# A change to a kernel

A Trainium2 kernel in Tile. Each change is traced through the code before it is run; then its result is given, and at the end why.

## The inputs

From the reference program:

~~~python
D_MODEL = 1024
BATCH = 1
SEQ = 2048
DEPTH = 1
D_MIX = 2 * D_MODEL
D_ATT = D_MIX // 2
ATT_HEAD_DIM = 64
ATT_HEADS = D_ATT // ATT_HEAD_DIM
ATT_STEPS = 128
DILATIONS = (1, 4, 16)
D_SSM = D_MIX - D_ATT
SSM_HEAD_DIM = 64
SSM_HEADS = D_SSM // SSM_HEAD_DIM
SSM_GROUPS = 2
SSM_STATE = 128
CONV_WIDTH = 4
CHUNK = 128
D_CONV = D_SSM + 2 * SSM_GROUPS * SSM_STATE
D_IN_PROJ = 4 * D_ATT + D_SSM + D_CONV + SSM_HEADS
SPLITS = (D_ATT, 2 * D_ATT, 3 * D_ATT, 4 * D_ATT, 4 * D_ATT + D_SSM, 4 * D_ATT + D_SSM + D_CONV)
NORM_EPS = 1e-5
kernel_name = 'hybrid_dilated_attn_ssd_block'
_drawn_inputs = setup_inputs
def setup_inputs(seed: int = 0) -> dict:
    key = jax.random.key(seed)
    ks = jax.random.split(key, 14)
    beta = (8.0 * DEPTH) ** -0.25
    f32 = jnp.float32
    x = jax.random.normal(ks[0], (BATCH, SEQ, D_MODEL), f32)
    col_scale = np.ones((D_IN_PROJ,), np.float32)
    col_scale[2 * D_ATT:3 * D_ATT] = beta
    col_scale[4 * D_ATT + D_SSM:4 * D_ATT + 2 * D_SSM] = beta
    w_in = jax.random.normal(ks[1], (DEPTH, D_MODEL, D_IN_PROJ), f32) * (D_MODEL ** -0.5) * jnp.asarray(col_scale)
    conv_w = jax.random.normal(ks[2], (DEPTH, CONV_WIDTH, D_CONV), f32) * (CONV_WIDTH ** -0.5)
    conv_b = 0.02 * jax.random.normal(ks[3], (DEPTH, D_CONV), f32)
    dt0 = jnp.exp(jax.random.uniform(ks[4], (DEPTH, SSM_HEADS), f32, math.log(1e-3), math.log(1e-1)))
    dt_bias = dt0 + jnp.log(-jnp.expm1(-dt0))
    a_log = jnp.log(jax.random.uniform(ks[5], (DEPTH, SSM_HEADS), f32, 1.0, 16.0))
    d_skip = 1.0 + 0.1 * jax.random.normal(ks[6], (DEPTH, SSM_HEADS), f32)
    att_norm_g = 1.0 + 0.1 * jax.random.normal(ks[7], (DEPTH, D_ATT), f32)
    ssm_norm_g = 1.0 + 0.1 * jax.random.normal(ks[8], (DEPTH, D_SSM), f32)
    w_out = jax.random.normal(ks[9], (DEPTH, D_MIX, D_MODEL), f32) * (D_MIX ** -0.5) * beta
    ln_g = 1.0 + 0.1 * jax.random.normal(ks[10], (DEPTH, D_MODEL), f32)
    ln_b = 0.02 * jax.random.normal(ks[11], (DEPTH, D_MODEL), f32)
    return {'x': x, 'w_in': w_in, 'conv_w': conv_w, 'conv_b': conv_b, 'dt_bias': dt_bias,
            'a_log': a_log, 'd_skip': d_skip, 'att_norm_g': att_norm_g, 'ssm_norm_g': ssm_norm_g,
            'w_out': w_out, 'ln_g': ln_g, 'ln_b': ln_b}
def setup_inputs(seed=0):
    import zlib
    import numpy as np
    out = dict(_drawn_inputs(seed))
    spreads = {}
    factors = {'conv_b': 3.806, 'ln_b': 2.849, 'd_skip': 2.683}
    for name, (base, spread) in spreads.items():
        noise = np.random.default_rng([zlib.crc32(name.encode()), seed]).standard_normal(out[name].shape)
        drawn = base * np.exp(spread * noise) if base else spread * noise
        out[name] = __import__('jax').numpy.asarray(drawn.astype(out[name].dtype))
    for name, factor in factors.items():
        out[name] = (out[name] * factor).astype(out[name].dtype)
    return out
~~~

## The kernel

This version passes the check below. Parts that the changes do not touch are left out, as marked.

~~~python
from contextlib import ExitStack
import numpy as np
import concourse.bass as bass
import concourse.tile as tile
from concourse import mybir
from concourse._compat import with_exitstack
F32 = mybir.dt.float32
F32R = mybir.dt.float32r
AF = mybir.ActivationFunctionType
OP = mybir.AluOpType
PSUM = bass.MemoryType.PSUM
DRAM = bass.MemoryType.DRAM
S = 2048
D = 1024
NR = 16
NJ = 128
# ... lines 17 to 22 left out
def hybrid_layer(ctx, tc, xT, xc, w52, wv, convw, convb, dtb, alog, dskp, gcol, wout,
                 lng, lnb, tabs, cst, out):
    nc = tc.nc
    def dap(t, off, ap):
        return bass.AP(tensor=t.tensor, offset=t.offset + off, ap=ap)
    ORDER = [*range(8, 16), *range(8)]
    consts = ctx.enter_context(tc.tile_pool(name="consts", bufs=1))
    dram = ctx.enter_context(tc.tile_pool(name="scr", bufs=1, space=DRAM))
    def dtile(name, shape):
        return dram.tile(shape, F32, name=name, tag=name)
    d_qh = [dtile(f"d_qh{i}", [128, S]) for i in range(8)]
    d_ql = [dtile(f"d_ql{i}", [128, S]) for i in range(8)]
# ... lines 35 to 41 stand in the diff
    d_T = {(p, n): dtile(f"d_T{p}{n}", [2, 128, 4, 512]) for p in range(2)
           for n in ("B11", "B21", "B22", "T1", "T2", "T3", "T4")}
    d_cu = [dtile(f"d_cu{i}", [128, 2, 512]) for i in range(12)]
    d_bc = [dtile(f"d_bc{g}", [128, 16, 2, 128]) for g in range(2)]
    d_cs = dtile("d_cs", [256, 128])
    d_us = [dtile(f"d_us{g}", [16, 128, 4, 128]) for g in range(2)]
    d_uh = [dtile(f"d_uh{g}", [4, 128, 2, 4, 128]) for g in range(2)]
# ... lines 49 to 57 left out
    gc = consts.tile([128, 16], F32, name="gc")
    def evac(i, o, a):
        if i % 2:
# ... lines 61 to 77 stand in the diff
            xh, xl = [[None, None] for k in range(8)], [[None, None] for k in range(8)]
            for i in range(2):
                for k in range(8):
                    xh[k][i] = xp.tile([128, 1024], F32R, name=f"xh{k}_{i}")
                    xl[k][i] = xp.tile([128, 1024], F32R, name=f"xl{k}_{i}")
            vw = {}
            COLS = ((0, 256), (256, 256), (512, 256), (768, 272))
# ... lines 85 to 91 stand in the diff
                vw[k] = (vh, vl)
            def v_mm(ps, pc, r, k):
                s = slice(r % 8 * NJ, r % 8 * NJ + NJ)
                h, l = xh[k][r // 8][:, s], xl[k][r // 8][:, s]
                ps = ps[:, 0:COLS[pc][1]]
# ... lines 97 to 101 left out
            def v_out(ps, pc, r):
                c0, w = COLS[pc][0], 256
                if pc == 3:
                    nc.vector.tensor_copy(dtj[:, 16 * r:16 * r + 16], ps[:, w:w + 16])
                r4, s4 = r // 4, r % 4
                if s4 == 0:
# ... lines 108 to 119 stand in the diff
                    nc.sync.dma_start(st[:, s], xT[k * 128:(k + 1) * 128, i * 1024:(i + 1) * 1024][:, s])
# ... lines 121 to 152 stand in the diff
                        if pc == 0:
                            load_x(k, i)
                        for r in range(8):
                            v_mm(pst[r], pc, 8 * i + r, k)
                    for r in range(8):
                        v_out(pst[r], pc, 8 * i + r)
                if pc == 0:
                    nc.sync.dma_start(ident, cst[:, 0:128])
                    nc.sync.dma_start(tri, cst[:, 128:256])
                    nc.sync.dma_start(cw, convw)
                    nc.sync.dma_start(cb, convb)
# ... lines 164 to 171 stand in the diff
        tp = c1.enter_context(tc.tile_pool(name="tp", bufs=1, reuse_waits="tile"))
        ev = c1.enter_context(tc.tile_pool(name="ev", bufs=6, reuse_waits="tile"))
        def token_side(p):
            T = []
            def step(nm):
                def f():
                    T.append([tp.tile([128, 4, 512], F32R, name=f"T{nm}{x}") for x in "hl"])
                    for a, t in enumerate(T[-1]):
                        nc.gpsimd.dma_start(t.rearrange("p k t -> p (k t)"),
# ... lines 181 to 212 stand in the diff
                    nc.tensor.matmul(ps, w[:, 0, k], th[:, k], start=start and k == 0, stop=False,
                                     skip_group_check=not start)
                    nc.tensor.matmul(ps, w[:, 0, k], tl[:, k], start=False, stop=False,
# ... lines 216 to 250 stand in the diff
                s = 512 * (2 * p + q)
                nc.sync.dma_start(d_za[i + ci][:, s:s + 512], e)
            return f
        def fin_qk(p, i, scale):
            dh, dl = (d_kh, d_kl) if scale == 1.0 else (d_qh, d_ql)
            def f(ci, q, e):
                hi = ev.tile([128, 512], F32R, name="ev")
                nc.scalar.activation(hi, e, AF.Copy, scale=scale)
                nc.vector.scalar_tensor_tensor(e, e, scale, hi.bitcast(F32), op0=OP.mult, op1=OP.subtract)
                s = slice(512 * (2 * p + q), 512 * (2 * p + q) + 512)
                nc.sync.dma_start(dh[i + ci][:, s], hi.bitcast(F32))
                nc.sync.dma_start(dl[i + ci][:, s], e)
            return f
        def fin_zs(p, i):
            t = cp.tile([128, 16, 2, 8, 8], F32, name="ez", bufs=1)
            def f(ci, q, e):
                nc.scalar.activation(t[:, :, ci, 4 * q:4 * q + 4].rearrange("p n r j -> p r n j"),
                                     e.rearrange("p (r n j) -> p r n j", r=4, j=8), AF.Silu)
                if (ci, q) == (1, 0):
                    nc.sync.dma_start(dap(d_zs[i // 4], 256 * p + i % 4 * 64,
                                          [[512, 128], [128 * 512, 16], [1, 128]]),
                                      t.rearrange("p n c r j -> p n (c r j)"))
            return f
        def fin_u(i):
            def f(ci, q, e):
                nc.sync.dma_start(d_cu[i + ci][:, q], e)
            return f
        def conv_tiles(i):
            U = []
            for ci in range(2):
                u = cp.tile([128, 19, NJ], F32, name="U", bufs=2)
                for tb in range(2):
                    nc.sync.dma_start(u[:, 3 + tb:19:4, :],
                                      d_cu[i + ci][:, tb].rearrange("p (s j) -> p s j", j=NJ))
                nc.sync.dma_start(u[:, 0, 1:NJ], d_cu[i + ci][:, 1, 3 * NJ:4 * NJ - 1])
                nc.gpsimd.memset(u[:, 0:3, 0:1], 0.0)
                U.append(u)
            return U
        def conv_fin(i, U):
# ... lines 290 to 320 stand in the diff
            nc.sync.dma_start(al, alog)
            bb = lambda a: a[:, None, :].to_broadcast([128, 16, 16])
            v3 = lambda a: a.rearrange("p (n h) -> p n h", h=16)
# ... lines 324 to 329 stand in the diff
            nc.scalar.activation(u, u, AF.Exp, scale=-1.0)
            z = dp.tile([128, 16, 16], F32, name="z")
            nc.vector.tensor_scalar(z, u, 2.0, None, op0=OP.add)
            nc.vector.reciprocal(z, z)
            nc.vector.tensor_tensor(z, z, u, op=OP.mult)
            z2 = dp.tile([128, 16, 16], F32, name="z2")
# ... lines 336 to 338 left out
            for m in (13, 11, 9, 7, 5, 3, 1):
                nc.vector.tensor_tensor(h, h, z2, op=OP.mult)
                nc.vector.tensor_scalar(h, h, 2.0 / m, None, op0=OP.add)
            nc.vector.tensor_tensor(h, h, z, op=OP.mult)
            nc.vector.tensor_scalar(xr, xr, 0.0, None, op0=OP.max)
            nc.vector.tensor_tensor(dts, xr, h, op=OP.add)
            nc.scalar.activation(al, al, AF.Exp)
# ... lines 346 to 351 stand in the diff
            nc.tensor.matmul(pc[:, 256:512], ones, a2, start=True, stop=True)
            nc.vector.tensor_copy(cs, v3(pc[:, 0:256]))
# ... lines 354 to 359 stand in the diff
                                    cs.rearrange("p n h -> p (n h)")[:, i * 128:(i + 1) * 128], ident)
# ... lines 361 to 452 stand in the diff
                    nc.sync.dma_start(d_uh[g][n][:, p], v4(t.bitcast(F32)))
        conv, zs = [("c", i) for i in range(0, 12, 2)], [("s", i) for i in range(0, 8, 2)]
        rest = []
        for i in range(0, 8, 2):
            rest += [("q", i), ("k", i), ("z", i)]
        one_ = [x for i in range(4) for x in (conv[i], zs[i])]
        jobs = [(0, x) for x in one_ + conv[4:]]
# ... lines 460 to 520 stand in the diff
        stp = c2.enter_context(tc.tile_pool(name="stp", bufs=2, side="right", reuse_waits="tile"))
        cm_ = c2.enter_context(tc.tile_pool(name="cm", bufs=1, side="right", reuse_waits="tile"))
        psN = c2.enter_context(tc.tile_pool(name="psN", bufs=2, space=PSUM, reuse_waits="tile"))
        io = c2.enter_context(tc.tile_pool(name="io", bufs=1, reuse_waits="tile"))
        psS = c2.enter_context(tc.tile_pool(name="psS", bufs=4, space=PSUM, reuse_waits="tile"))
        psT = c2.enter_context(tc.tile_pool(name="psT", bufs=2, space=PSUM, reuse_waits="tile"))
        f2 = lambda a: a.rearrange("p r j -> p (r j)")
        f4 = lambda a: a.rearrange("p a b j -> p (a b j)")
        def load_pair(pr):
            A = {"pr": pr, "num": [], "tab": {}, "v": {}, "q": {0: []}, "k": []}
            A["st"] = stp.tile([128, 192], F32, name="st")
            return A
        def load_qk(A):
            pr = A["pr"]
            for x, src, to in (("qh", d_qh, A["q"][0]), ("kh", d_kh, A["k"]),
                               ("ql", d_ql, A["q"][0]), ("kl", d_kl, A["k"])):
                t = (io if x[0] == "q" else qk[pr % 2]).tile([128, NR, NJ], F32R, name=x, bufs=1)
                nc.gpsimd.dma_start(f2(t), src[pr])
                to.append(t)
        def load_dil(A, d):
            pr = A["pr"]
            tb = A["tab"][d] = io.tile([128, 2, (128, 256, 256)[d]], F32, name=f"tb{d}", bufs=1)
# ... lines 543 to 549 stand in the diff
                c = kh * 16 + blk
            elif d == 1:
# ... lines 552 to 554 left out
            return A["st"][:, c:c + 1]
# ... lines 556 to 569 left out
        def first(d, qd, b):
            return d == 0 or qd == 0 and (d == 1 or b == 0)
        def scores(A, d, qd, half):
            P = io.tile([128, 2, 2, 256], F32, name="P", bufs=3)
            tab = A["tab"][d]
            sp = [psS.tile([128, 512], F32, name="S") for h in range(2)]
# ... lines 576 to 595 left out
            for h in range(2):
                for b in range(2):
# ... lines 598 to 600 left out
                    c0 = 256 * b
# ... lines 602 to 612 left out
        def transposes(d, qd, half, P):
            pts = {}
            for which in (0, 1):
# ... lines 616 to 618 left out
                tp = psT.tile([128, 2, 2, 128], F32, name="T")
# ... lines 620 to 626 left out
        def values(A, d, qd, half, pts):
            if half == 0:
                if qd == 0:
                    A["num"].append(cm_.tile([128, NR, NJ], F32, name="num", bufs=6))
                A["N"] = psN.tile([128, 512], F32, name="N")
            nm, num, v = A["N"], A["num"][d], A["v"][d]
# ... lines 633 to 651 left out
        def statistics(A, part):
            pr, st, dst = A["pr"], A["st"], d_st[A["pr"]]
# ... lines 654 to 670 left out
        def weights(A, part):
            m_, s_ = A["cm"][:, :, 0], A["cm"][:, :, 1]
            if part == 0:
                mm = A["mm"] = cm_.tile([128, 32], F32, name="mm")
# ... lines 675 to 679 left out
            mm = A["mm"]
# ... lines 681 to 686 left out
        def combine(A, d):
            pr = A["pr"]
            last = pr == 7
# ... lines 690 to 692 left out
            acc = A.get("acc")
            if d < 3:
# ... lines 695 to 699 left out
                if d == 2 and last:
                    for i in range(4):
                        u7.append(io.tile([128, 2, 2, 128], F32, name="PT", bufs=4).rearrange("p a b t -> p (a b) t"))
# ... lines 703 to 718 left out
        W, SP, u7, free, os_ = {}, {}, [], [], []
        def big(name, dt=F32R):
            pool, n = ring[name]
            return f2(pool.tile([128, NR, NJ], dt, name=name.split("_")[0], bufs=n))
# ... lines 723 to 743 left out
        def split(n, br, cs=slice(0, 8)):
# ... lines 745 to 760 left out
        raw, sr = {}, {}
# ... lines 762 to 820 left out
        TA = 2
        E = mybir.EngineType
        with tc.manual_schedule(engines={E.PE, E.DVE, E.Activation, E.Pool}):
# ... lines 824 to 879 left out
            small = stp.tile([128, 192], F32, name="st")
# ... lines 881 to 931 left out
        steps = qpos[:, None] - kpos[None, :]
# ... lines 933 to 951 left out
    A = {}
# ... lines 953 to 970 left out
def kernel(**inputs):
# ... lines 972 to 975 left out
    args = [nc.dram_tensor(n, a.shape, mybir.dt.from_np(a.dtype), kind="ExternalInput").ap()
            for n, a in arrays.items()]
    args.append(nc.dram_tensor("out_0_dram", (S, D), F32, kind="ExternalOutput").ap())
# ... lines 979 to 983 left out
~~~

## The check

Each version is built for the chip and then run in the instruction-level simulator with its race detector on. The run must end, and the outputs must be finite and agree with the reference within bounds. A version can fail by a data race, a semaphore race, a deadlock, NaN or inf, wrong values, a read of memory that it has not written, or a refusal by the build. The simulator fills memory that was never written with NaN and refuses most reads of bytes that still belong to an earlier tile. Tile gives a tile its slot at its first write; tiles of one tag take their slots in the order in which the code first writes them, while other ready work may be reordered; a deadlock over slots is found when the kernel is built.

## Change 1, to the kernel above

~~~diff
--- before.py
+++ after.py
@@ -35,7 +35,8 @@
     d_kh = [dtile(f"d_kh{i}", [128, S]) for i in range(8)]
     d_kl = [dtile(f"d_kl{i}", [128, S]) for i in range(8)]
     d_za = [dtile(f"d_za{i}", [128, S]) for i in range(8)]
-    d_v = [dtile(f"d_v{d}", [16, 128, D]) for d in range(3)]
+    d_v = dtile("d_v", [S, D])
+    d_wc = dtile("d_wc", [12, 7, 128, 1024])
     d_dt = dtile("d_dt", [128, 16, 16])
     d_xs = [dtile(f"d_xs{g}", [16, 128, 4, 128]) for g in range(2)]
     d_zs = [dtile(f"d_zs{g}", [16, 128, 2, 4, 64]) for g in range(2)]
@@ -61,17 +62,30 @@
             nc.vector.tensor_copy(o, a)
         else:
             nc.scalar.copy(o, a)
-    LEFT = ("B11", "B21", "T2", "T1", "T3", "B22", "T4")
+    LEFT = ("B11", "T1", "B21", "T2", "B22", "T4", "T3")
     with ExitStack() as c1:
         sm = c1.enter_context(tc.tile_pool(name="sm", bufs=1))
-        pp = c1.enter_context(tc.tile_pool(name="pp", bufs=4, space=PSUM))
-        ss = c1.enter_context(tc.tile_pool(name="ss", bufs=4, space=PSUM))
+        pp = c1.enter_context(tc.tile_pool(name="pp", bufs=5, space=PSUM))
+        ss = c1.enter_context(tc.tile_pool(name="ss", bufs=3, space=PSUM))
         tri = sm.tile([128, 128], F32, name="tri")
-        ones = sm.tile([128, 128], F32, name="ones")
-        nc.gpsimd.memset(ones, 1.0)
         cw = sm.tile([128, 12, 4], F32, name="cw")
         cb = sm.tile([128, 12], F32, name="cb")
         dsk = sm.tile([128, 8], F32, name="dsk")
+        def sums_load(pool, p, k):
+            r = [pool.tile([128, 1024], F32, name="st", bufs=4 if p == 0 else 2) for _ in range(2)]
+            for h in range(2):
+                kk = k + 4 * h
+                nc.sync.dma_start(r[h], xT[kk * 128:(kk + 1) * 128, p * 1024:(p + 1) * 1024])
+            return r
+        def sums_part(pool, p, k, r, c):
+            b11, b12, b21, b22 = r[0][:, 0:512], r[0][:, 512:1024], r[1][:, 0:512], r[1][:, 512:1024]
+            nm, o, a, b = (("T1", b11, b12, b11), ("T3", b12, b22, b12), ("T2", b22, b22, b11),
+                           ("T4", b21, b22, b21))[c]
+            nc.vector.tensor_tensor(o, a, b, op=OP.subtract)
+            t = pool.tile([128, 2, 512], F32R, name="to", bufs=6 if p == 0 else 1)
+            nc.scalar.copy(t[:, 0], o)
+            nc.vector.tensor_tensor(t[:, 1], o, t[:, 0].bitcast(F32), op=OP.subtract)
+            nc.sync.dma_start(dap(d_T[p, nm], k * 512, [[2048, 128], [128 * 2048, 2], [1, 512]]), t.bitcast(F32))
         with tc.tile_pool(name="ts", bufs=1, reuse_waits="tile") as ts, \
                 tc.tile_pool(name="xp", bufs=1, reuse_waits="tile") as xp, \
                 tc.tile_pool(name="vp", bufs=1, side="right", reuse_waits="tile") as vp:
@@ -85,7 +99,7 @@
             def load_v(pc, k):
                 c0, w = COLS[pc]
                 vh, vl = [vp.tile([128, 272], F32R, name=f"v{p}{k}")[:, 0:w] for p in "hl"]
-                raw = vp.tile([128, 272], F32, name="vraw", bufs=2)[:, 0:w]
+                raw = vp.tile([128, 272], F32, name="vraw", bufs=5)[:, 0:w]
                 nc.sync.dma_start(raw, wv[:, k, c0:c0 + w])
                 nc.scalar.copy(vh, raw)
                 nc.gpsimd.tensor_tensor(vl, raw, vh.bitcast(F32), op=OP.subtract)
@@ -108,12 +122,8 @@
                     vts[0] = vp.tile([128, 4, 256], F32, name="vt", bufs=2)
                 vt = vts[0]
                 evac(r, vt[:, s4, :], ps[:, 0:w])
-                nc.sync.dma_start(dap(d_v[2], r * 8 * D + c0, [[128 * D, 16], [D, 8], [1, w]]), vt[:, s4, :])
                 if s4 == 3:
-                    nc.sync.dma_start(dap(d_v[0], r4 * 4 * 128 * D + c0, [[D, 128], [128 * D, 4], [1, w]]), vt)
-                    for n in range(4):
-                        nc.sync.dma_start(dap(d_v[1], (4 * n + r4) * 128 * D + c0, [[D, 32], [32 * D, 4], [1, w]]),
-                                          vt[32 * n:32 * n + 32])
+                    nc.sync.dma_start(dap(d_v, r4 * 4 * 128 * D + c0, [[D, 128], [128 * D, 4], [1, w]]), vt)
             def load_x(k, i):
                 st = ts.tile([128, 1024], F32, name="st", bufs=4)
                 for s in [slice(0, 512), slice(512, 1024)] if k == i == 0 else [slice(0, 1024)]:
@@ -121,32 +131,15 @@
                     nc.scalar.copy(xh[k][i][:, s], st[:, s])
                     nc.vector.tensor_tensor(xl[k][i][:, s], st[:, s], xh[k][i].bitcast(F32)[:, s],
                                             op=OP.subtract)
-            def sums(p, k):
-                r = [ts.tile([128, 1024], F32, name="st", bufs=4) for _ in range(2)]
-                for h in range(2):
-                    kk = k + 4 * h
-                    nc.sync.dma_start(r[h], xT[kk * 128:(kk + 1) * 128, p * 1024:(p + 1) * 1024])
-                b11, b12, b21, b22 = r[0][:, 0:512], r[0][:, 512:1024], r[1][:, 0:512], r[1][:, 512:1024]
-                sub = lambda o, a, b: nc.vector.tensor_tensor(o, a, b, op=OP.subtract)
-                sub(b11, b12, b11)
-                sub(b12, b22, b12)
-                sub(b22, b22, b11)
-                sub(b21, b22, b21)
-                for t, names in zip(r, (("T1", "T3"), ("T4", "T2"))):
-                    h = ts.tile([128, 1024], F32R, name="tp", bufs=6)
-                    l = ts.tile([128, 1024], F32R, name="tp", bufs=6)
-                    nc.scalar.copy(h, t)
-                    nc.vector.tensor_tensor(l, t, h.bitcast(F32), op=OP.subtract)
-                    for a, x in enumerate((h, l)):
-                        for c, nm in enumerate(names):
-                            nc.sync.dma_start(d_T[p, nm][a][:, k], x.bitcast(F32)[:, 512 * c:512 * c + 512])
-                for nm, kk, s in (("B11", k, 0), ("B21", k + 4, 0), ("B22", k + 4, 512)):
-                    for a, x in enumerate((xh, xl)):
-                        nc.sync.dma_start(d_T[p, nm][a][:, k], x[kk][p].bitcast(F32)[:, s:s + 512])
+            def quarters(p):
+                for k in range(4):
+                    for nm, kk, s in (("B11", k, 0), ("B21", k + 4, 0), ("B22", k + 4, 512)):
+                        for a, x in enumerate((xh, xl)):
+                            nc.sync.dma_start(d_T[p, nm][a][:, k], x[kk][p].bitcast(F32)[:, s:s + 512])
             for pc in range(4):
                 for i in range(2):
-                    pst = [pp.tile([128, 512], F32, name="pp") for _ in range(4)]
-                    pst += [ss.tile([128, 512], F32, name="ss") for _ in range(4)]
+                    pst = [pp.tile([128, 512], F32, name="pp") for _ in range(5)]
+                    pst += [ss.tile([128, 512], F32, name="ss") for _ in range(3)]
                     for k in range(8):
                         if i == 0:
                             load_v(pc, k)
@@ -164,8 +157,12 @@
                     nc.sync.dma_start(dsk, dskp)
                     nc.sync.dma_start(gc, gcol)
                 if pc < 2:
-                    for k in range(4):
-                        sums(pc, k)
+                    for k in (2 * pc, 2 * pc + 1):
+                        r = sums_load(ts, 0, k)
+                        for c in range(4):
+                            sums_part(ts, 0, k, r, c)
+                if pc in (1, 2):
+                    quarters(pc - 1)
             nc.sync.dma_start(d_dt.rearrange("j r h -> j (r h)"), dtj)
         wp = c1.enter_context(tc.tile_pool(name="wp", bufs=7, reuse_waits="tile"))
         wr = c1.enter_context(tc.tile_pool(name="wr", bufs=7, reuse_waits="tile"))
@@ -181,32 +178,49 @@
                                             d_T[p, nm][a].rearrange("p k t -> p (k t)"))
                 return f
             return T, [step(nm) for nm in LEFT]
-        def column_side(ct0, ct1):
-            W, q = [], []
-            for ct in (ct0, ct1):
-                for h in range(2):
-                    t = wr.tile([128, 4, 128], F32, name="wr")
-                    nc.sync.dma_start(t, w52[ct][:, 4 * h:4 * h + 4, :])
-                    q.append(t)
-            a11, a12, a21, a22 = q
-            s1 = wr.tile([128, 4, 128], F32, name="wr")
-            tt = lambda o, a, b, op=OP.subtract: nc.vector.tensor_tensor(o, a, b, op=op)
-            def two(src):
+        def column_load(ct0, ct1):
+            q = {nm: wr.tile([128, 4, 128], F32, name="wr") for nm in ("S1", "A11", "A12", "A22", "A21")}
+            for nm, ct, h in (("A21", ct1, 0), ("A22", ct1, 1), ("A11", ct0, 0), ("A12", ct0, 1)):
+                nc.sync.dma_start(q[nm], w52[ct][:, 4 * h:4 * h + 4, :])
+            return q
+        def column_side(q, save=None):
+            W = []
+            tt = lambda o, a, b, op=OP.subtract: nc.vector.tensor_tensor(q[o], q[a], q[b], op=op)
+            def two(nm):
                 t = wp.tile([128, 2, 4, 128], F32R, name="w")
-                nc.scalar.copy(t[:, 0], src)
-                nc.gpsimd.tensor_tensor(t[:, 1], src, t[:, 0].bitcast(F32), op=OP.subtract)
+                nc.scalar.copy(t[:, 0], q[nm])
+                nc.gpsimd.tensor_tensor(t[:, 1], q[nm], t[:, 0].bitcast(F32), op=OP.subtract)
+                if save is not None:
+                    nc.sync.dma_start(d_wc[save, len(W)], t.bitcast(F32).rearrange("p a k c -> p (a k c)"))
                 W.append(t)
             def first():
-                tt(s1, a21, a22, OP.add)
-                tt(a21, a11, a21)
-                two(a11)
+                tt("S1", "A21", "A22", OP.add)
+                two("A11")
+                tt("A21", "A11", "A21")
             def second():
-                two(a12)
-                tt(a11, s1, a11)
-                tt(a12, a12, a11)
-            return W, [first, second] + [lambda t=t: two(t) for t in (a11, s1, a21, a12, a22)]
-        def products(W, T, fin, after, to=None):
-            after = list(after)
+                two("S1")
+            def third():
+                tt("A11", "S1", "A11")
+                two("A12")
+            def fourth():
+                two("A11")
+                tt("A12", "A12", "A11")
+            return W, [first, second, third, fourth] + [lambda nm=nm: two(nm) for nm in ("A12", "A22", "A21")]
+        def column_reload(u):
+            W = []
+            def two():
+                t = wp.tile([128, 2, 4, 128], F32R, name="w")
+                nc.gpsimd.dma_start(t.rearrange("p a k c -> p (a k c)"), d_wc[u, len(W)])
+                W.append(t)
+            return W, [two] * 7
+        later, count = {}, [0]
+        def after(n, f):
+            later.setdefault(count[0] + n, []).append(f)
+        def flush():
+            while later.get(count[0]):
+                later[count[0]].pop(0)()
+            count[0] += 1
+        def products(W, T, fin, to=None):
             def mm(ps, i, start=True):
                 w, (th, tl) = W[i], T[i]
                 for k in range(4):
@@ -216,35 +230,40 @@
                                      skip_group_check=not start)
                     nc.tensor.matmul(ps, w[:, 1, k], th[:, k], start=False, stop=(k == 3),
                                      skip_group_check=not start)
-                for f in after[i]:
-                    f()
             def keep(ps):
                 e = ev.tile([128, 512], F32, name="ev")
                 nc.scalar.copy(e, ps)
                 return e
-            def put(ci, q, a, b, e, op=OP.add):
+            def put(ci, q, a, e, op=OP.add):
                 if to:
                     v = lambda x: x.rearrange("p (s j) -> p s j", j=NJ)
-                    nc.vector.tensor_tensor(to(ci, q), v(a), v(b), op=op)
+                    nc.vector.tensor_tensor(to(ci, q), v(a), v(e), op=op)
                 else:
-                    nc.vector.tensor_tensor(e, a, b, op=op)
-                fin(ci, q, e)
-            pa, pb, pc, pd = [pp.tile([128, 512], F32, name="pp") for _ in range(4)]
+                    nc.vector.tensor_tensor(e, a, e, op=op)
+                after(1, lambda: fin(ci, q, e))
+            pa, pd, pc, pb = [pp.tile([128, 512], F32, name="pp") for _ in range(4)]
             mm(pa, 0)
             p1 = keep(pa)
-            mm(pb, 1)
-            put(0, 0, p1, pb, p1)
-            mm(pa, 2, False)
+            flush()
+            mm(pc, 1)
+            p5 = keep(pc)
+            flush()
+            mm(pb, 2)
+            put(0, 0, pb, p1)
+            flush()
+            mm(pa, 3, False)
             u2 = keep(pa)
-            mm(pc, 3)
-            p5 = keep(pc)
-            mm(pa, 4, False)
-            u3 = keep(pa)
-            put(1, 1, u3, p5, p5)
-            mm(pc, 5, False)
-            put(0, 1, u2, pc, u2)
-            mm(pd, 6)
-            put(1, 0, u3, pd, u3, OP.subtract)
+            flush()
+            mm(pc, 4, False)
+            put(0, 1, pc, u2)
+            flush()
+            mm(pd, 5)
+            p4 = keep(pd)
+            flush()
+            mm(pa, 6, False)
+            put(1, 1, pa, p5)
+            put(1, 0, pa, p4, OP.subtract)
+            flush()
         def fin_z(p, i):
             def f(ci, q, e):
                 nc.scalar.activation(e, e, AF.Silu)
@@ -290,31 +309,38 @@
             def f(ci, q, e):
                 nc.vector.tensor_copy(U[ci][:, 1 + q, 1:NJ], U[ci][:, 17 + q, 0:NJ - 1])
                 if (ci, q) in ((1, 0), (0, 1)):
-                    conv_out(U[ci], i + ci)
+                    for n, g in enumerate(conv_steps(U[ci], i + ci)):
+                        after(n, g)
             return f
-        def conv_out(U, i):
-            acc = cp.tile([128, NR, NJ], F32, name="acc", bufs=1)
-            nc.vector.tensor_scalar(acc, U[:, 0:16, :], cw[:, i, 0:1], None, op0=OP.mult)
-            for j in range(1, 4):
-                nc.vector.scalar_tensor_tensor(acc, U[:, j:j + 16, :], cw[:, i, j:j + 1], acc,
-                                               op0=OP.mult, op1=OP.add)
-            o = U[:, 0:16, :].rearrange("p s j -> p (s j)").rearrange("p (n r j) -> p n r j", r=NR, j=8)
-            for b in range(4):
-                nc.scalar.activation(o.rearrange("p n (b s) j -> p b s n j", b=4)[:, b],
-                                     acc.rearrange("p (s b) (n j) -> p b s n j", b=4, j=8)[:, b],
-                                     AF.Silu, bias=cb[:, i:i + 1])
-            o2 = o.rearrange("p n r j -> p n (r j)")
-            if i < 8:
-                t = d_xs[i // 4]
-                nc.sync.dma_start(dap(t, (i % 4) * 128, [[512, 128], [128 * 512, 16], [1, 128]]), o2)
-            else:
-                t = d_bc[i % 2]
-                nc.sync.dma_start(dap(t, ((i - 8) // 2) * 128, [[4096, 128], [256, 16], [1, 128]]), o2)
+        def conv_steps(U, i):
+            acc = []
+            def first():
+                acc.append(cp.tile([128, NR, NJ], F32, name="acc", bufs=1))
+                nc.scalar.activation(acc[0], U[:, 0:16, :], AF.Copy, scale=cw[:, i, 0:1])
+            def tap(j):
+                return lambda: nc.vector.scalar_tensor_tensor(acc[0], U[:, j:j + 16, :], cw[:, i, j:j + 1], acc[0],
+                                                              op0=OP.mult, op1=OP.add)
+            def last():
+                o = U[:, 0:16, :].rearrange("p s j -> p (s j)").rearrange("p (n r j) -> p n r j", r=NR, j=8)
+                for b in range(4):
+                    nc.scalar.activation(o.rearrange("p n (b s) j -> p b s n j", b=4)[:, b],
+                                         acc[0].rearrange("p (s b) (n j) -> p b s n j", b=4, j=8)[:, b],
+                                         AF.Silu, bias=cb[:, i:i + 1])
+                o2 = o.rearrange("p n r j -> p n (r j)")
+                if i < 8:
+                    t = d_xs[i // 4]
+                    nc.sync.dma_start(dap(t, (i % 4) * 128, [[512, 128], [128 * 512, 16], [1, 128]]), o2)
+                else:
+                    t = d_bc[i % 2]
+                    nc.sync.dma_start(dap(t, ((i - 8) // 2) * 128, [[4096, 128], [256, 16], [1, 128]]), o2)
+            return [first, tap(1), tap(2), tap(3), last]
         dts = sm.tile([128, 16, 16], F32, name="dts")
         cs = sm.tile([128, 16, 16], F32, name="cs")
         een = sm.tile([128, 16, 16], F32, name="een")
         dec = sm.tile([128, 16, 16], F32, name="dec")
         def decays(dp):
+            ones = dp.tile([128, 128], F32, name="ones")
+            nc.gpsimd.memset(ones, 1.0)
             dtbt = dp.tile([128, 16], F32, name="dtbt")
             nc.sync.dma_start(dtbt, dtb)
             al = dp.tile([128, 16], F32, name="al")
@@ -324,6 +350,7 @@
             xr = dp.tile([128, 16, 16], F32, name="xr")
             for r in range(NR):
                 nc.sync.dma_start(xr[8 * r:8 * r + 8], dap(d_dt, r * 16, [[256, 8], [2048, 16], [1, 16]]))
+            yield
             nc.vector.tensor_tensor(xr, xr, bb(dtbt), op=OP.add)
             u = dp.tile([128, 16, 16], F32, name="u")
             nc.scalar.activation(u, xr, AF.Abs)
@@ -346,6 +373,7 @@
             nc.vector.tensor_scalar(al, al, -1.0, None, op0=OP.mult)
             adt = dp.tile([128, 16, 16], F32, name="adt")
             nc.vector.tensor_tensor(adt, dts, bb(al), op=OP.mult)
+            yield
             pc = ss.tile([128, 512], F32, name="ss")
             a2 = adt.rearrange("p n h -> p (n h)")
             nc.tensor.matmul(pc[:, 0:256], tri, a2, start=True, stop=True)
@@ -354,6 +382,7 @@
             nc.vector.tensor_tensor(een, v3(pc[:, 256:512]), cs, op=OP.subtract)
             nc.scalar.activation(een, een, AF.Exp)
             nc.scalar.activation(dec, v3(pc[:, 256:512]), AF.Exp)
+            yield
             pt2 = ss.tile([128, 512], F32, name="ss")
             for i in range(2):
                 nc.tensor.transpose(pt2[:, i * 128:(i + 1) * 128],
@@ -361,92 +390,107 @@
             cst2 = dp.tile([128, 2, 128], F32, name="cst2")
             nc.vector.tensor_copy(cst2, pt2[:, 0:256].rearrange("p (i l) -> p i l", l=128))
             nc.sync.dma_start(dap(d_cs, 0, [[128, 128], [128 * 128, 2], [1, 128]]), cst2)
-        def split_w(e):
+        def split_w(e, hf):
             g = gc[:, e:e + 1]
-            for hf in range(2):
-                s = slice(hf * 512, hf * 512 + 512)
-                raw = cp.tile([128, 512], F32, name="woraw", bufs=2)
-                nc.sync.dma_start(raw, wout[e * 128:(e + 1) * 128, s])
+            s = slice(hf * 512, hf * 512 + 512)
+            raw = cp.tile([128, 512], F32, name="woraw", bufs=2)
+            nc.sync.dma_start(raw, wout[e * 128:(e + 1) * 128, s])
+            def f():
                 t = cp.tile([128, 2, 512], F32R, name="wot", bufs=2)
                 nc.scalar.activation(t[:, 0], raw, AF.Copy, scale=g)
                 nc.vector.scalar_tensor_tensor(t[:, 1], raw, g, t[:, 0].bitcast(F32), op0=OP.mult,
                                                op1=OP.subtract)
                 nc.sync.dma_start(d_wo[e][:, :, s], t.bitcast(F32))
-        def ssd(n, g):
-            xs = sd.tile([128, 4, 128], F32, name="xs", bufs=2)
+            after(2, f)
+        b64 = lambda a, n, g: a[:, n, 8 * g:8 * g + 8][:, :, None].to_broadcast([128, 8, 64])
+        h64 = lambda a: a.rearrange("p (h e) -> p h e", e=64)
+        v4 = lambda a: a.rearrange("p (c l) -> p c l", l=128)
+        def ssd_load(n, g):
+            A = dict(n=n, g=g)
+            A["csb"] = csb = sd.tile([128, 8, 128], F32, name="csb", bufs=1)
+            A["xs"] = xs = sd.tile([128, 4, 128], F32, name="xs", bufs=2)
             nc.sync.dma_start(xs, d_xs[g][n])
-            bc = sd.tile([128, 2, 128], F32, name="bc", bufs=2)
+            A["bc"] = bc = sd.tile([128, 2, 128], F32, name="bc", bufs=2)
             nc.sync.dma_start(bc, d_bc[g][:, n])
-            csb = sd.tile([128, 8, 128], F32, name="csb", bufs=1)
             nc.sync.dma_start(csb, dap(d_cs, (n * 16 + g * 8) * 128, [[0, 128], [128, 8], [1, 128]]))
-            zt = sd.tile([128, 2, 4, 64], F32, name="zt", bufs=1)
-            nc.sync.dma_start(zt, d_zs[g][n])
-            hs = slice(8 * g, 8 * g + 8)
-            b64 = lambda a: a[:, n, hs][:, :, None].to_broadcast([128, 8, 64])
-            h64 = lambda a: a.rearrange("p (h e) -> p h e", e=64)
+            return A
+        def ssd1(A):
+            n, g, xs, bc, csb = [A[k] for k in ("n", "g", "xs", "bc", "csb")]
             px = ss.tile([128, 512], F32, name="ss")
             for c in range(4):
                 nc.tensor.transpose(px[:, c * 128:(c + 1) * 128], xs[:, c, :], ident)
-            xdt = sd.tile([128, 512], F32, name="xdt")
-            nc.vector.tensor_tensor(h64(xdt), h64(px), b64(dts), op=OP.mult)
-            pb = ss.tile([128, 512], F32, name="ss")
+            A["xdt"] = xdt = sd.tile([128, 512], F32, name="xdt")
+            nc.vector.tensor_tensor(h64(xdt), h64(px), b64(dts, n, g), op=OP.mult)
+            A["pb"] = pb = ss.tile([128, 512], F32, name="ss")
             nc.tensor.transpose(pb[:, 0:128], bc[:, 0, :], ident)
             nc.tensor.matmul(pb[:, 128:256], bc[:, 0, :], bc[:, 1, :], start=True, stop=True)
-            cbm = sd.tile([128, 128], F32, name="cbm")
-            nc.vector.tensor_tensor(cbm, pb[:, 128:256], tri, op=OP.mult)
+            nc.vector.tensor_tensor(pb[:, 256:384], pb[:, 128:256], tri, op=OP.mult)
             if n < 15:
-                bs = [sd.tile([128, 128], F32R, name=f"bs{p}") for p in "hl"]
+                A["bs"] = bs = [sd.tile([128, 128], F32R, name=f"bs{p}", bufs=2) for p in "hl"]
                 nc.scalar.copy(bs[0], pb[:, 0:128])
                 nc.vector.tensor_tensor(bs[1], pb[:, 0:128], bs[0].bitcast(F32), op=OP.subtract)
-                xde = sd.tile([128, 512], F32, name="xde")
-                nc.gpsimd.tensor_tensor(h64(xde), h64(xdt), b64(een), op=OP.mult)
-                xds = [sd.tile([128, 512], F32R, name=f"xde{p}") for p in "hl"]
-                nc.scalar.copy(xds[0], xde)
-                nc.gpsimd.tensor_tensor(xds[1], xde, xds[0].bitcast(F32), op=OP.subtract)
-            e2 = sd.tile([128, 4, 128], F32, name="e2")
+                A["xde"] = xde = sd.tile([128, 512], F32, name="xde")
+                nc.gpsimd.tensor_tensor(h64(xde), h64(xdt), b64(een, n, g), op=OP.mult)
+            A["mt"] = mt = sd.tile([128, 8, 128], F32, name="mt")
+            for h in range(8):
+                nc.scalar.activation(mt[:, h, :], csb[:, h, :], AF.Relu, scale=-1.0,
+                                     bias=cs[:, n, 8 * g + h:8 * g + h + 1])
+        def ssd2(A):
+            n, g, csb, mt, pb = [A[k] for k in ("n", "g", "csb", "mt", "pb")]
+            nc.scalar.activation(mt, mt, AF.Exp, scale=-1.0)
+            nc.vector.tensor_tensor(mt, mt, pb[:, 256:384][:, None, :].to_broadcast([128, 8, 128]), op=OP.mult)
+            if n < 15:
+                A["xds"] = xds = [sd.tile([128, 512], F32R, name=f"xde{p}") for p in "hl"]
+                nc.scalar.copy(xds[0], A["xde"])
+                nc.gpsimd.tensor_tensor(xds[1], A["xde"], xds[0].bitcast(F32), op=OP.subtract)
             if n:
+                A["e2"] = e2 = sd.tile([128, 4, 128], F32, name="e2")
                 ce = csb.rearrange("p (q a) l -> p q a l", a=2)
                 for a in range(2):
                     nc.scalar.activation(e2[64 * a:64 * a + 64], ce[64 * a:64 * a + 64, :, a, :], AF.Exp)
-            mt = sd.tile([128, 8, 128], F32, name="mt", bufs=1)
-            for h in range(8):
-                nc.vector.tensor_scalar(mt[:, h, :], csb[:, h, :], cs[:, n, 8 * g + h:8 * g + h + 1],
-                                        0.0, op0=OP.subtract, op1=OP.min)
-            nc.scalar.activation(mt, mt, AF.Exp)
-            nc.vector.tensor_tensor(mt, mt, cbm[:, None, :].to_broadcast([128, 8, 128]), op=OP.mult)
+        def ssd3(A):
+            g = A["g"]
+            A["xd"] = xd = sd.tile([128, 4, 128], F32, name="xd")
+            for c in range(4):
+                nc.scalar.activation(xd[:, c], A["xs"][:, c], AF.Copy, scale=dsk[:, 4 * g + c:4 * g + c + 1])
+            A["zt"] = zt = sd.tile([128, 2, 4, 64], F32, name="zt", bufs=1)
+            nc.sync.dma_start(zt, d_zs[g][A["n"]])
+        def ssd4(A):
+            n, g, xdt, mt, xd = [A[k] for k in ("n", "g", "xdt", "mt", "xd")]
+            if n:
+                po = ss.tile([128, 512], F32, name="ss")
+                for c in range(4):
+                    nc.tensor.matmul(po[:, c * 128:(c + 1) * 128], H[g][:, c * 128:(c + 1) * 128],
+                                     A["bc"][:, 1, :], start=True, stop=True)
+                y = sd.tile([128, 4, 128], F32, name="y")
+                nc.vector.tensor_tensor(y, v4(po), A["e2"], op=OP.mult)
+                if n < 15:
+                    nc.gpsimd.tensor_tensor(h64(H[g]), h64(H[g]), b64(dec, n, g), op=OP.mult)
             pd = ss.tile([128, 512], F32, name="ss")
             for h in range(8):
                 a = h % 2
                 nc.tensor.matmul(pd[64 * a:64 * a + 64, (h // 2) * 128:(h // 2) * 128 + 128],
                                  xdt[:, h * 64:h * 64 + 64], mt[:, h, :], start=True, stop=True)
-            y = sd.tile([128, 4, 128], F32, name="y")
-            v4 = lambda a: a.rearrange("p (c l) -> p c l", l=128)
-            xd = sd.tile([128, 4, 128], F32, name="xd")
-            nc.gpsimd.tensor_tensor(xd, xs, dsk[:, 4 * g:4 * g + 4][:, :, None].to_broadcast([128, 4, 128]),
-                                    op=OP.mult)
+            nc.vector.tensor_tensor(xd, v4(pd), xd, op=OP.add)
             if n:
-                po = ss.tile([128, 512], F32, name="ss")
-                for c in range(4):
-                    nc.tensor.matmul(po[:, c * 128:(c + 1) * 128], H[g][:, c * 128:(c + 1) * 128],
-                                     bc[:, 1, :], start=True, stop=True)
-                nc.vector.tensor_tensor(y, v4(po), e2, op=OP.mult)
                 nc.gpsimd.tensor_tensor(xd, xd, y, op=OP.add)
-            nc.vector.tensor_tensor(y, v4(pd), xd, op=OP.add)
-            yz = y.rearrange("p c (h l) -> p c h l", h=2)
-            nc.gpsimd.tensor_tensor(yz, yz, zt.rearrange("p h c l -> p c h l"), op=OP.mult)
-            nc.sync.dma_start(d_us[g][n], y)
+        def ssd5(A):
+            n, g, xd, zt = [A[k] for k in ("n", "g", "xd", "zt")]
             if n < 15:
+                bs, xds = A["bs"], A["xds"]
                 pst = ss.tile([128, 512], F32, name="ss")
                 for i, (a, b) in enumerate(((0, 0), (0, 1), (1, 0))):
                     nc.tensor.matmul(pst, bs[a], xds[b], start=(i == 0), stop=(i == 2))
                 if n:
-                    nc.gpsimd.tensor_tensor(h64(H[g]), h64(H[g]), b64(dec), op=OP.mult)
                     nc.vector.tensor_tensor(H[g], H[g], pst, op=OP.add)
                 else:
                     nc.vector.tensor_copy(H[g], pst)
+            yz = xd.rearrange("p c (h l) -> p c h l", h=2)
+            nc.vector.tensor_tensor(yz, yz, zt.rearrange("p h c l -> p c h l"), op=OP.mult)
+            nc.sync.dma_start(d_us[g][n], xd)
             if n < 4:
                 yh, yl = [sd.tile([128, 512], F32R, name=f"xde{p}") for p in "hl"]
-                y1 = y.rearrange("p c l -> p (c l)")
+                y1 = xd.rearrange("p c l -> p (c l)")
                 nc.scalar.copy(yh, y1)
                 nc.vector.tensor_tensor(yl, y1, yh.bitcast(F32), op=OP.subtract)
                 for p, t in enumerate((yh, yl)):
@@ -460,61 +504,97 @@
         jobs += [(1, x) for x in one_ + [conv[4], rest[0], conv[5]] + rest[1:]]
         jobs += [(2, x) for x in rest]
         base = {"c": 40, "s": 32, "q": 0, "k": 8, "z": 24}
+        cts = [(base[k] + i, base[k] + i + 1) for _, (k, i) in jobs]
         T, steps = token_side(0)
-        W, prep = column_side(*[base[jobs[0][1][0]] + jobs[0][1][1] + i for i in range(2)])
-        for f in prep[:3]:
+        q = column_load(*cts[0])
+        W, prep = column_side(q)
+        for f in prep[:4]:
             f()
         for f in steps:
             f()
-        for f in prep[3:]:
+        for f in prep[4:]:
             f()
+        q = column_load(*cts[1])
         units = [(n, g) for n in range(16) for g in range(2)]
-        done = 0
+        spots = [7 * 22 + (5 * i if i < 14 else 70 + (17 * (i - 14)) // 4) for i in range(32)]
+        SSD, global_q = {}, [None]
+        def ssd_plan():
+            def load(i):
+                SSD[i] = ssd_load(*units[i])
+            for i, at in enumerate(spots):
+                n0 = at - count[0]
+                after(max(0, n0 - 2 if i else 0), lambda i=i: load(i))
+                for d, f in ((0, ssd1), (1, ssd2), (2, ssd3), (3, ssd4), (4, ssd5)):
+                    after(n0 + d + (i == 0), lambda i=i, f=f: f(SSD[i]))
         cps = ExitStack()
         cp = cps.enter_context(tc.tile_pool(name="cpa", bufs=1, side="right", reuse_waits="tile"))
-        decays(cp)
-        for m, (ph, (kind, i)) in enumerate(jobs):
-            p = ph % 2
-            hooks = [[] for _ in range(7)]
-            nT, nW = T, None
-            if m + 1 < len(jobs):
-                ph2, (kind2, i2) = jobs[m + 1]
-                nW, prep = column_side(base[kind2] + i2, base[kind2] + i2 + 1)
-                for j in range(7):
-                    hooks[j].append(prep[j])
-                if ph2 != ph:
-                    nT, steps = token_side(ph2 % 2)
+        E = mybir.EngineType
+        with tc.manual_schedule(engines={E.PE, E.DVE, E.Activation, E.Pool}):
+            sub = ExitStack()
+            dps = decays(sub.enter_context(tc.tile_pool(name="dtp", bufs=1, side="right", reuse_waits="tile")))
+            next(dps)
+            for j in range(32):
+                later.setdefault(2 * j + 1, []).append(lambda j=j: split_w(j // 2, j % 2))
+            raws = {}
+            for m, (ph, (kind, i)) in enumerate(jobs):
+                p = ph % 2
+                nT = T
+                if m + 1 < len(jobs):
+                    ph2 = jobs[m + 1][0]
+                    if ph2 == 2:
+                        nW, prep = column_reload(m + 1 - 32)
+                    else:
+                        u = [x for _, x in jobs[32:]].index(jobs[m + 1][1]) if jobs[m + 1][1] in rest else None
+                        nW, prep = column_side(q, u)
                     for j in range(7):
-                        hooks[j].append(steps[j])
-            to = None
-            if kind == "c" and p == 0:
-                fin = fin_u(i)
-            elif kind == "c":
-                U = conv_tiles(i)
-                to = lambda ci, q: U[ci][:, 5 + q:19:4, :]
-                fin = conv_fin(i, U)
-            elif kind == "s":
-                fin = fin_zs(p, i)
-            elif kind == "z":
-                fin = fin_z(p, i)
-            else:
-                fin = fin_qk(p, i, -0.125 if kind == "q" else 1.0)
-            products(W, T, fin, hooks, to)
-            W, T = nW, nT
-            if ph == 0:
-                for e in range(2 * m, min(16, 2 * m + 2)):
-                    split_w(e)
-            if m in (9, 20):
-                cps.close()
-            if m == 9:
-                cp = cps.enter_context(tc.tile_pool(name="cpb", bufs=1, side="right", reuse_waits="tile"))
-            if m == 20:
-                sd = c1.enter_context(tc.tile_pool(name="sd", bufs=1, side="right", reuse_waits="tile"))
-                H = [sd.tile([128, 512], F32, name=f"H{g}") for g in range(2)]
-            upto = max(0, min(32, (m - 20) * 32 // 21))
-            while done < upto:
-                ssd(*units[done])
-                done += 1
+                        after(j, prep[j])
+                    if ph2 != ph:
+                        nT, steps = token_side(ph2 % 2)
+                        for j in range(7):
+                            after(j, steps[j])
+                if m + 2 < len(jobs) and jobs[m + 2][0] < 2:
+                    def load(m=m):
+                        global_q[0] = column_load(*cts[m + 2])
+                    after(6, load)
+                to = None
+                if kind == "c" and p == 0:
+                    fin = fin_u(i)
+                elif kind == "c":
+                    U = conv_tiles(i)
+                    to = lambda ci, q, U=U: U[ci][:, 5 + q:19:4, :]
+                    fin = conv_fin(i, U)
+                elif kind == "s":
+                    fin = fin_zs(p, i)
+                elif kind == "z":
+                    fin = fin_z(p, i)
+                else:
+                    fin = fin_qk(p, i, -0.125 if kind == "q" else 1.0)
+                if 5 <= m < 9:
+                    for c in range(4):
+                        after(1 + c, lambda c=c, k=m - 5: sums_part(sums, 1, k, raws[k], c))
+                    if m < 8:
+                        after(6, lambda k=m - 4: raws.__setitem__(k, sums_load(sums, 1, k)))
+                products(W, T, fin, to)
+                W, T, q = nW, nT, global_q[0]
+                if m in (1, 2, 3):
+                    next(dps, None)
+                if m == 4:
+                    sub.close()
+                    sums = sub.enter_context(tc.tile_pool(name="sums", bufs=1, side="right", reuse_waits="tile"))
+                    raws[0] = sums_load(sums, 1, 0)
+                if m == 9:
+                    sub.close()
+                    cps.close()
+                    cp = cps.enter_context(tc.tile_pool(name="cpb", bufs=1, side="right", reuse_waits="tile"))
+                if m == 21:
+                    while later.get(count[0]):
+                        later[count[0]].pop(0)()
+                    cps.close()
+                    sd = c1.enter_context(tc.tile_pool(name="sd", bufs=1, side="right", reuse_waits="tile"))
+                    H = [sd.tile([128, 512], F32, name=f"H{g}") for g in range(2)]
+                    ssd_plan()
+            while any(later.values()):
+                flush()
     with ExitStack() as c2:
         qk = [c2.enter_context(tc.tile_pool(name=f"qk{i}", bufs=1, side="right", reuse_waits="tile"))
               for i in range(2)]
@@ -543,7 +623,15 @@
             c0 = (512, 256, 0)[d]
             nc.sync.dma_start(tb, tabs[2 * pr:2 * pr + 2, :, c0:c0 + tb.shape[2]].rearrange("h p c -> p h c"))
             v = A["v"][d] = io.tile([128, 16, 128], F32, name="v", bufs=3)
-            nc.gpsimd.dma_start(v, d_v[d][:, :, pr * 128:pr * 128 + 128].rearrange("b p e -> p b e"))
+            c0 = pr * 128
+            if d == 0:
+                nc.gpsimd.dma_start(v, dap(d_v, c0, [[D, 128], [128 * D, 16], [1, 128]]))
+            elif d == 1:
+                for n in range(4):
+                    nc.gpsimd.dma_start(v[:, 4 * n:4 * n + 4], dap(d_v, 32 * n * D + c0, [[128 * D, 4], [D, 32],
+                                                                                        [512 * D, 4], [1, 128]]))
+            else:
+                nc.gpsimd.dma_start(v, dap(d_v, c0, [[128 * D, 16], [D, 8], [8 * D, 16], [1, 128]]))
         def stat(A, k, d, h, blk):
             kh = 2 * k + h
             if d == 0:
~~~

### Trace

1. Hunks in order.
- `d_v` becomes one `[S, D]` scratch; `d_wc` `[12, 7, 128, 1024]` is new.
- `LEFT` is permuted; PSUM pools become `pp` 5 and `ss` 3; `ones` moves into `decays`.
- `sums` becomes `sums_load`/`sums_part` (tags `st`, `to`) plus `quarters`.
- `vraw` gets 5 buffers; V stores collapse into one.
- `column_side` splits into `column_load`, four steps, `column_reload`.
- `after`/`flush` is a queue keyed on `count`; `products` is reordered and its `fin` calls deferred.
- `conv_out` becomes five deferred `conv_steps`, tag `acc`.
- `decays` becomes a generator; `split_w` is deferred; `ssd` is cut into `ssd1`..`ssd5`.
- The job loop runs inside `tc.manual_schedule(engines={E.PE, E.DVE, E.Activation, E.Pool})`.
- `load_dil` gathers from `d_v`.

2. V layout. The store puts row r*128 + j at `r4 * 4 * 128 * D` with `[[D, 128], [128 * D, 4], [1, w]]`. For d=1 the removed store placed token (r = 4*r4+s4, j = 32n+p') in block 4n+r4, row 32*s4+p'. The new read `[[128 * D, 4], [D, 32], [512 * D, 4], [1, 128]]` from 32nD gives partition (s4, p') and block r4 at 512*r4+128*s4+32n+p': equal. For d=2, partition (r, j%8) and block j//8 at 128r+j%8+8*(j//8): equal. The removed store also paired `[16, 8, w]` with a `[128, w]` operand of equal size, and that version built.

3. Sums. Is any term read after being overwritten? T1 = b12-b11 into b11; T3 = b22-b12 into b12; T2 = b22-T1 into b22; T4 = T2-b21 into b21. These are the removed formulas. Every (p, k) is produced: p=0 at pc 0 (k 0,1) and pc 1 (k 2,3); p=1 at jobs 5..8 (k 0..3). `quarters(0)` runs at pc 1 and `quarters(1)` at pc 2, after `load_x` at pc 0 filled all of `xh`. Token side 1 is first loaded during job 9, later than all of these.

4. Does the product algebra pair up? W order: A11, S1, A12, A11 (now S1-A11 = S2), A12 (now A12-S2 = S4), A22, A21 (now A11-A21 = S3). T order: B11, T1, B21, T2, B22, T4, T3. pa takes P1, then S2·T2, then S3·T3; pc takes S1·T1, then S4·B22; pb takes A12·B21; pd takes A22·T4. The outputs are pb+p1, pc+u2, pa+p5 and pa-p4, consistent with the former set. Each `put` has one PSUM input and one SBUF input, which respects the Trainium skill's PSUM page on a VectorE instruction's single PSUM tensor input.

5. Slots of `w` and `wr`. `wp` has 7 slots. At count 7m+j, `prep[j]` comes after product j and makes exactly one `two`, so the slot of W[j] is already out of use. Column loads for job m+2 are queued at 7m+6, after `prep[6]`; they need four of seven `wr` slots at once and S1 later, and all their predecessors lie earlier. `global_q[0]` is read after the flush that sets it, so job m+1 sees cts[m+2]. The `d_wc` save index follows jobs[32:], matching `column_reload(m + 1 - 32)`. No cycle shows here.

6. The `ev` tag, 6 slots, for a q or k job: p1, p5, u2, hi, p4, hi, then the next p1, hi, hi. At the densest point p5, p4, the next p1 and two hi tiles must coexist, five in all; the others await stores of completed work. That fits.

7. The `acc` tag. Question: can two convolutions overlap on `acc`, which is `cp.tile([128, NR, NJ], F32, name="acc", bufs=1)`? Job m=10 is the first phase-1 conv (phase 0 has 8+2 = 10 jobs), so count starts at 70.
- Product 4, count 74: `put(0, 1, pc, u2)` queues fin(0,1) by `after(1, ...)` at 75.
- Flush 75: fin(0,1) meets `(ci, q) in ((1, 0), (0, 1))` and queues `first` at 75 (same list, still being popped), tap1 at 76, tap2 at 77, tap3 at 78, `last` at 79.
- Product 6, count 76: `put(1, 0, pa, p4, OP.subtract)` queues fin(1,0) at 77.
- Flush 77 is in job 11, after its product 0: tap2 of channel 0 was queued first and runs; then fin(1,1), fin(1,0); the latter queues channel 1's `first` at 77, its taps at 78..80, its `last` at 81.

8. Consequence for the slot. Channel 1's `first` is `nc.scalar.activation(acc[0], U[:, 0:16, :], AF.Copy, ...)`, the first write of a second `acc` tile, emitted at 77. Channel 0's `acc` still has tap3 at 78 and the four reads in `last`, `nc.scalar.activation(..., acc[0].rearrange(...)[:, b], AF.Silu, ...)`, at 79. With one slot, the second tile's write must wait for the first tile's release, which depends on those reads. Both are on ScalarE.

9. Can the scheduler move `last` ahead? `E.Activation` is named in `manual_schedule`, so ScalarE's order is the written one, and the Trainium skill's PSUM page has ScalarE's queue as strict FIFO, so the chip would not move it either. `last` of channel 0 stands behind `first` of channel 1, which waits for that `last`. The cycle closes. The former `conv_out` emitted all of one channel's work before the next channel's, so it had no such overlap. Not using `acc[0]` by name collision: each `conv_steps` call owns its list, so two distinct tiles of one tag exist.

10. Is phase 0 free of it? Phase-0 conv jobs take `fin_u`, which never touches `acc`. Every phase-1 conv (m = 10, 12, 14, 16, 18, 20) repeats the pattern with the same offsets.

11. Remaining places. `decays` yields three times; one `next` before the loop and three at m = 1, 2, 3 finish it before `sub.close()` at m=4. `split_w` holds at most two `woraw` tiles. At m=21 the last conv `last` falls at 147+4 = 151, before `cps.close()` at 154. For `ssd`, starts are at least 4 counts apart, `mt` lives from d=0 to d=3, and `csb` is reloaded two counts before the next start, after `ssd2`; no overlap. Relu then Exp with scale -1 gives exp(min(csb-cs, 0)), as before. Full SBUF totals cannot be formed from the printed lines.

12. Weighing. Data layout, algebra and other tags close. The `acc` overlap is certain under the fixed ScalarE order and is met when the slots are assigned in the build, before any value is computed. What remains uncertain is how strictly the manual schedule holds the written order. The forecast is a slot deadlock at the first phase-1 convolution.

Verdict before the run: it deadlocks (chance of passing: 12 in 100).

### Result

The version deadlocked.

~~~text
DeadlockException: Deadlock detected!
Tile U_4526 (needed by I-4527, InstDMACopy from kernel.py::302) is waiting for a slot of tag 'U' (without tag= or offset=, a tile's tag is its name) of pool 'cpb' (bufs=2); all of that tag's slots are held by U_4219, U_4224.
Tile acc_4397 (needed by I-4398, InstActivation from kernel.py::319) is waiting for a slot of tag 'acc' (without tag= or offset=, a tile's tag is its name) of pool 'cpb' (bufs=1); all of that tag's slots are held by acc_4341.
Tile wr_4518 (needed by I-4524, InstDMACopy from kernel.py::184) is waiting for a slot of tag 'wr' (without tag= or offset=, a tile's tag is its name) of pool 'wr' (bufs=7); all of that tag's slots are held by wr_4360, wr_4361, wr_4362, wr_4363, wr_4364, wr_4520, wr_4521.
If the tiles on a line above must be live at the same time, raise bufs= for their tag or give some of them another tag.
  line 1067, in kernel: with tile.TileContext(nc, **OPTS) as tc:
~~~

## Trying a fix

Steps 7 to 9 found this: `acc_4397`, wanted by ScalarE's `I-4398`, is channel 1's `first`; `acc_4341` is channel 0's, unreleased until its later `last`. The waiting `U_4526` and `wr_4518` follow from that stall. Channel 1 must start behind that `last`.

~~~diff
--- before.py
+++ after.py
@@ -311,5 +311,5 @@
                 if (ci, q) in ((1, 0), (0, 1)):
                     for n, g in enumerate(conv_steps(U[ci], i + ci)):
-                        after(n, g)
+                        after(n + 2 * ci, g)
             return f
         def conv_steps(U, i):
~~~

Channel 0 keeps counts 75 to 79. Channel 1 moves to 79 to 83, and at 79 its `first` is queued behind channel 0's `last`. Its own `last` at 83 precedes the `U` tiles of job 12 at 84, and for job 20 it falls at 153, before `cps.close()`. No space is added. The remaining risk is a second fault in the `ssd` stages or the SBUF totals. Chance of passing: 75 in 100.

The patched version was refused by the build.

~~~text
ValueError: Unable to balance aps with more than 3 dims for APs v_11634 and d_v_100 with shapes [128, 4, 1, 128] and [4, 32, 4, 128]; aps [[2048, 128], [128, 4], [1, 1], [1, 128]] and [[131072, 4], [1024, 32], [524288, 4], [1, 128]]
  Generated at kernel.py:631
  line 1067, in kernel: with tile.TileContext(nc, **OPTS) as tc:
~~~

### A second try, on top of the first

The slot deadlock is gone; another fault that it hid now shows. In `load_dil` the branch for `d == 1` issues a DMA whose `d_v` side is `[4, 32, 4, 128]` with steps 131072, 1024, 524288 and 1. None of its dims merge, so it keeps four, and the message refuses to balance more than 3. The change brought this in with its single `[S, D]` scratch; step 2 checked the addresses, not the dim count. The branch for `d == 2` has the same slip: `[16, 8, 16, 128]`, steps 128D, D, 8D and 1. A repair needs pieces of three dims with unchanged addresses: per (n, s), 32 partitions at row 128s + 32n with block step 512D; per r, 8 partitions at row 128r with block step 8D.

~~~diff
--- before.py
+++ after.py
@@ -629,8 +629,12 @@
             elif d == 1:
                 for n in range(4):
-                    nc.gpsimd.dma_start(v[:, 4 * n:4 * n + 4], dap(d_v, 32 * n * D + c0, [[128 * D, 4], [D, 32],
-                                                                                        [512 * D, 4], [1, 128]]))
+                    for s in range(4):
+                        nc.gpsimd.dma_start(v[32 * s:32 * s + 32, 4 * n:4 * n + 4],
+                                            dap(d_v, (128 * s + 32 * n) * D + c0,
+                                                [[D, 32], [512 * D, 4], [1, 128]]))
             else:
-                nc.gpsimd.dma_start(v, dap(d_v, c0, [[128 * D, 16], [D, 8], [8 * D, 16], [1, 128]]))
+                for r in range(16):
+                    nc.gpsimd.dma_start(v[8 * r:8 * r + 8], dap(d_v, 128 * r * D + c0,
+                                                                [[D, 8], [8 * D, 16], [1, 128]]))
         def stat(A, k, d, h, blk):
             kh = 2 * k + h
~~~

Each piece has equal three-dim shapes on both sides, `[32, 4, 128]` or `[8, 16, 128]`. The 16 pieces of a tile cover it exactly once: 4 by 4 groups of 32 partitions and 4 blocks, or 16 groups of 8 partitions and 16 blocks. No space is added. Per `v` tile the DMAs rise from 4 and 1 to 16 each on the Pool queue. A wrong value or a race elsewhere could still show, since no run has yet reached the simulator. Chance of passing: 77 in 100.

The patched version passed the check.

The patched version passed, so the slot order, the split reads of `d_v` and the outputs hold in the simulator; it was not run on a chip. The patch cures both faults for the check. It gives up the overlap of the two channels' steps and replaces the few large gathers for `d == 1` and `d == 2` by 16 smaller DMAs per `v` tile. No run tested the `d == 2` hunk alone, so its refusal is not proven.

## Why change 1 failed

One slot is freed only after the old tile's readers; this comes from `bufs=1` and the deadlock message. The earlier `conv_out` protected the tag by writing one channel's work whole before the next.

The second rule comes from the build's refusal: it does not balance a DMA whose access pattern keeps more than three dims. Before the change, `d_v[d]` was already stored in block order, so each load walked block, row and column, and each of the stores had three dims at most.

On a chip. The build stops while the instructions are being ordered, so no program exists and nothing reaches a chip.

The trace in hindsight. The cause was reached. Steps 7 to 9 decided it: `bufs=1`, the overlapping counts and a held ScalarE order all hold. The result settles step 12's doubt whether the manual schedule keeps the written order closely enough to close the cycle. Step 9 rested partly on reading `manual_schedule` by its name; the FIFO rule it cited concerns the engine queue, not the builder. Step 5's statement that no cycle shows for `wr` stands by itself: the patch left the `wr` lines alone, and their line of the message went with the ScalarE stall. Step 2's address arithmetic holds, but it did not count the dims of the new reads, so the trace missed the second fault. The pass of the patched version supports the data layout and the values that the other steps derived.

To carry over. When one block of work is cut into deferred steps, list the counts at which each instance first writes and last reads its tile, and compare the tiles live at once with the tag's `bufs`. If more are live than there are slots and a held engine order puts the new tile's first write ahead of work that the last read of every tile holding one of the tag's slots is or needs, a slot deadlock follows. When a DMA's access pattern is rewritten, check its addresses and also count the dims that do not merge.
